# A change to a kernel

A Trainium2 kernel in raw Bass. Each change is traced through the code before it is run; then its result is given, and at the end why.

## The inputs

From the reference program:

~~~python
D_MODEL = 1024
BATCH = 1
SEQ = 256
DEPTH = 2
N_MEM = 256
HEAD_DIM = 64
ROPE_THETA = 500000.0
ROPE_FRACTION = 4
RMS_EPS = 1e-6
NEG_INF = -1e30
TINY = 1e-20
DSA_HEADS = 8
DSA_IDX_HEADS = 8
DSA_IDX_DIM = 32
DSA_TOPK = 256
DSA_QBLOCK = 128
MOBA_HEADS = 8
MOBA_BLOCK = 256
MOBA_TOPK = 3
MOBA_QBLOCK = 32
NSA_HEADS = 16
NSA_GROUPS = 4
NSA_CMP_LEN = 32
NSA_CMP_STRIDE = 16
NSA_SEL_LEN = 64
NSA_SEL_TOPK = 16
NSA_WINDOW = 512
NSA_QBLOCK = 32
NSA_FORCE = 1e4
MEM_HEADS = 4
MEM_HEAD_DIM = 128
D_FF = ((8 * D_MODEL + 3 * 256 - 1) // (3 * 256)) * 256
AB_SIZES = (DSA_HEADS * HEAD_DIM, HEAD_DIM, HEAD_DIM, DSA_IDX_HEADS * DSA_IDX_DIM, DSA_IDX_DIM, DSA_IDX_HEADS, MOBA_HEADS * HEAD_DIM, MOBA_HEADS * HEAD_DIM, MOBA_HEADS * HEAD_DIM)
AB_WIDTH = sum(AB_SIZES)
AB_MIX_WIDTH = (DSA_HEADS + MOBA_HEADS) * HEAD_DIM
C_SIZES = (NSA_HEADS * HEAD_DIM,) + (NSA_GROUPS * HEAD_DIM,) * 6 + (NSA_HEADS * 3,)
C_WIDTH = sum(C_SIZES)
C_MIX_WIDTH = NSA_HEADS * HEAD_DIM
def setup_inputs(seed=0):
    out = dict(first_inputs(seed))
    for name, value in second_inputs(seed + 1).items():
        if name != "x":
            out[name + "_2"] = value
    return out
def setup_inputs(seed=0):
    import zlib
    import numpy as np
    out = dict(_drawn_inputs(seed))
    spreads = {}
    factors = {'norm_mem': 8.0,
     'norm_mem_src': 7.384,
     'dsa_q_norm': 8.0,
     'dsa_k_norm': 8.0,
     'moba_q_norm': 8.0,
     'moba_k_norm': 8.0,
     'nsa_q_norm': 8.0,
     'nsa_kcmp_norm': 8.0,
     'nsa_ksel_norm': 8.0,
     'nsa_kwin_norm': 8.0,
     'nsa_cmp_pos_k': 7.731,
     'mem_q_norm': 8.0,
     'mem_k_norm': 8.0,
     'gm_ln_b_2': 20.39,
     'mla_q_norm_g_2': 8.0,
     'mla_kv_norm_g_2': 4.918,
     'hg_norm_g_2': 23.431,
     'ffn_norm_g_2': 3.654,
     'gm_ln_g_2': 8.0,
     'gm_b_s_2': 2.682,
     'ff_conv_b_2': 8.0}
    for name, (base, spread) in spreads.items():
        noise = np.random.default_rng([zlib.crc32(name.encode()), seed]).standard_normal(out[name].shape)
        drawn = base * np.exp(spread * noise) if base else spread * noise
        out[name] = jnp.asarray(drawn.astype(out[name].dtype))
    for name, factor in factors.items():
        out[name] = (out[name] * factor).astype(out[name].dtype)
    return out
~~~

## The kernel

This version passes the check below. Parts that the changes do not touch are left out, as marked.

~~~python
from contextlib import ExitStack
import numpy as np
import concourse.bass as bass
from concourse import mybir
F32 = mybir.dt.float32
I32 = mybir.dt.int32
ALU = mybir.AluOpType
ACT = mybir.ActivationFunctionType
AX_X = mybir.AxisListType.X
P = 128
TOK = 256
TT = TOK // P
D = 1024
DK = D // P
HD = 64
# ... lines 16 to 24 left out
MEM_HEADS, MEM_DIM = 4, 128
# ... lines 26 to 37 left out
HALVES = (slice(0, P), slice(P, TOK))
class Linear:
    def __init__(self, name, kind, K, N, freer):
        self.name, self.kind, self.K, self.N, self.freer = name, kind, K, N, freer
def ffn_tail(tag):
    return [Linear("up" + tag, "S", DK, 2 * FT, "dve"), Linear("down" + tag, "S", FT, DK, "dve")]
def make_plan():
# ... lines 45 to 65 left out
        else:
            plan += [Linear("hg_f", "S", DK, 8, "act"), Linear("hg_q", "S", DK, 8, "dve"),
                     Linear("hg_v", "T", DK, 8, "dve"),
                     Linear("hg_g", "F", DK, 8, "act"), Linear("hg_o", "F", DK, DK, "dve")]
        plan += [Linear(f"cup{i}", "S", DK, 2 * FT, "dve"), Linear(f"cdown{i}", "S", FT, DK, "dve")]
    tile = group = pairs = 0
    freed = {"dve": 0, "act": 0}
    who, used, counts = [], [], [0, 0]
    for lin in plan:
        lin.tile0, lin.g0 = tile, group
        n = {"F": lin.N, "T": 2 * -(-lin.N // 4), "S": 0, "V": TT, "W": 1}[lin.kind]
        places = [[SPARE] if lin.name[:5] in ("memk0", "memk1", "memva") or lin.name in LATENT else [(group + i) % 2] for i in range(n)]
        engines = [lin.freer] * n
        if lin.kind == "V":
            lin.panels = [(tile + 4 * lin.K * p, group + TT + p - 1) for p in range(1, lin.N // 4)]
            places += [PANEL] * len(lin.panels)
            engines += ["dve"] * len(lin.panels)
        if lin.kind == "S":
            grows = lin.grows = lin.K < lin.N or lin.name.startswith("hg")
            if lin.name.startswith("hg"):
                lin.units = [("half", (0, 1))] if lin.name == "hg_f" else []
                lin.units += [("pair", (n, n + 1)) for n in range(2 * len(lin.units), lin.N, 2)]
            elif lin.name.startswith("gm_u"):
                lin.units = [("pair", (n, n + 1)) if n in GM_PAIRED else ("one", (n + e,))
                             for n in range(0, lin.N, 2) for e in range(1 if n in GM_PAIRED else 2)]
# ... lines 91 to 96 left out
            else:
                lin.units = [("pair", (n, n + 1)) for n in range(0, lin.N - TAIL, 2)]
                lin.units.append(("tail", tuple(range(lin.N - TAIL, lin.N))))
# ... lines 100 to 105 left out
            for kind, ns in lin.units:
                for n in ns:
                    lin.at[n] = group + len(places)
                    if kind != "pair":
                        places.append([(group + len(places)) % 2])
# ... lines 111 to 119 left out
        lin.groups = len(places)
        for engine, place in zip(engines, places):
# ... lines 122 to 126 left out
    last, waits = {}, []
    for g, place in enumerate(used):
        need = {}
        for bank in place:
# ... lines 131 to 144 left out
PLAN, FREER, TILES, USED, BANK_WAITS = make_plan()
# ... lines 146 to 175 left out
NORM_NSA = (NSA_HEADS + 2 * NSA_GROUPS) * HD
# ... lines 177 to 187 left out
HID, TM, QT = 0, 5632, 11008
QRT, KT, KWT, OT, PB, PT, MEMS = QT + 2048, QT + 4096, QT + 6144, QT + 7168, QT + 9216, QT + 10752, QT + 11776
ARENA = MEMS + 2 * DK * TOK
def build(nc, stream, adaw_d, crow_d, xin, memin, cols_d, rows_d, gmrows_d, gmws_d, cmpw_d, consts_d, pos_d, out_d):
    with ExitStack() as ctx:
# ... lines 193 to 208 left out
        stat = sb("stat", [P, 7, 56])
        att_s = sb("att_s", [P, 3, 3, 2])
        pair01 = ctx.enter_context(nc.psum_tensor("pair01", [P, 2, 512], F32))
# ... lines 212 to 214 left out
        banks = [pair01[:, 0, :], pair01[:, 1, :], *singles, pair56[:, 0, :], pair56[:, 1, :], bank7]
# ... lines 216 to 221 left out
        def sem(name):
            if name not in sems:
                sems[name] = ctx.enter_context(nc.semaphore(name))
            return sems[name]
# ... lines 226 to 243 left out
        tm = view(TM, TT, 2688)
# ... lines 245 to 249 left out
        memT, mT = view(MEMS, DK, TOK), view(MEMS + DK * TOK, DK, TOK)
# ... lines 251 to 294 left out
        def add_units(tag, pairs, make):
            first = len(units)
# ... lines 297 to 351 left out
        U_MEM0 = add_units("mem0", 2, mem_unit)
        U_NSA = [add_units("nsa", 8, nsa_units(kind)) for kind in range(3)]
        U_MEM1 = add_units("mem1", 2, mem_unit)
# ... lines 355 to 423 left out
        for lin in PLAN.values():
# ... lines 425 to 446 left out
        def _(pool):
# ... lines 448 to 486 left out
            pool.wait_ge(sem("freed_dve"), FREER[PLAN["hg_q"].g0 + PLAN["hg_q"].groups - 1][1])
# ... lines 488 to 493 left out
        def _(pe):
            seen, released = [0], [0]
            def mm(out, lhsT, rhs, start, stop):
                return nc.tensor.matmul(out, lhsT, rhs, start=start, stop=stop)
            def tile(t, n=1):
                d = t // SLAB
                while seen[0] <= d:
                    pe.wait_ge(sem(f"slab_in{seen[0] % RING}"), 16 * (seen[0] // RING + 1))
                    seen[0] += 1
                at = t % (RING * SLAB) * P
                return ring[:, at:at + n * P]
            def release(ins, free, t):
                n = t // SLAB - released[0]
                if n > 0 and free:
                    ins.then_inc(sem("slab_used"), n)
                    released[0] += n
            def bank_free(g):
                for engine, n in BANK_WAITS[g].items():
                    if engine == "dve" and n in HALF_FREED:
                        pe.wait_ge(sem("x_half"), HALF_FREED[n])
                    else:
                        pe.wait_ge(sem("freed_" + engine), n)
            def linear(name, moving, ready=None, after=None, norm=None, head=0):
# ... lines 517 to 519 left out
                def whole(n):
# ... lines 521 to 527 left out
                    last.then_inc(sem("mm_done"), 1)
                def half(n, first, i):
# ... lines 530 to 540 left out
                    if i == 1:
                        last.then_inc(sem("mm_done"), 1)
# ... lines 543 to 555 left out
                elif lin.kind == "T":
                    for p in range(0, lin.N, 4):
                        w = min(4, lin.N - p)
                        for tt in range(TT):
# ... lines 560 to 566 left out
                            last.then_inc(sem("mm_done"), 1)
# ... lines 568 to 571 left out
            def panels(name, ready):
                lin = PLAN[name]
                t, g = lin.tile0, lin.g0
                for tt in range(TT):
# ... lines 576 to 581 left out
                    last.then_inc(sem("mm_done"), 1)
                for u, (t, g) in enumerate(lin.panels):
# ... lines 584 to 601 left out
                    product(5, 1, lambda j: h[:, 2 * j + 1, HALVES[0]], given(0, 1)).then_inc(sem("panel_first"), 1)
                    if u == 0:
                        pe.wait_ge(sem("moving_summed"), MOVING_SUMS[name] + 1)
                    else:
                        pe.wait_ge(sem("freed_dve"), FREER[g - 1][1])
# ... lines 607 to 611 left out
                    product(3, 0, lambda j: h[:, 2 * j + 1, HALVES[1]], summed(3)).then_inc(sem("mm_done"), 1)
            def seven(name, moving, sums, ready, sums_done, norm=None, after=None):
# ... lines 614 to 626 left out
                def whole(t, g):
# ... lines 628 to 631 left out
                    last.then_inc(sem("mm_done"), 1)
                def pair(p, t, g):
# ... lines 634 to 672 left out
                    ins.then_inc(sem("mm_done"), 1)
                p = 0
                for kind, ns in lin.units:
# ... lines 676 to 682 left out
                    else:
                        for i in range(TT):
                            for at in range(len(ns)):
# ... lines 686 to 688 left out
                                elif kind == "tail":
                                    bank = banks[LATE[at]]
                                    if at == 0:
                                        pe.wait_ge(sem("freed_dve"), FREER[g - 1][1])
                                        before = lambda: norm_sum(norm, 0)
                                last = half(at, i, t + at * lin.K, bank, kind == "half", before)
                                if i == 1:
                                    last.then_inc(sem("mm_done"), 1)
# ... lines 697 to 708 left out
            def norm_sum(name, i):
# ... lines 710 to 715 left out
                mm(out, ones, h[:, DK - 1, HALVES[i]], False, True).then_inc(sem("sum_done"), 1)
# ... lines 717 to 732 left out
            def turns(name, ready=None, value=1):
                first, jobs = turn_sets[name]
# ... lines 735 to 742 left out
            def memory_products(i):
                emitted = [0]
                def more():
# ... lines 746 to 748 left out
                    tt, k = divmod(n % (2 * DK), DK)
                    g, w = lin.g0 + tt, lin.N
                    if n == 0:
                        pe.wait_ge(sem("mT_done"), i + 1)
                    if k == 0:
                        bank_free(g)
                    last = mm(banks[SPARE][:, 0:w * P], mT[:, k, tt * P:tt * P + P], tile(lin.tile0 + k * w, w),
                              k == 0, k == DK - 1)
                    release(last, tt == 0 and k == 0, lin.tile0)
                    if k == DK - 1:
                        last.then_inc(sem("mm_done"), 1)
                return more
            def latent_products(n):
# ... lines 762 to 764 left out
                t, g = lin.tile0, lin.g0 + max(n - 2, 0)
                bank_free(g)
                if n < 2:
                    for m in range(lin.N):
                        for k in range(lin.K):
                            last = mm(banks[SPARE][:, m * TOK:m * TOK + TOK], tile(t + m * lin.K + k),
                                      (ckvT if n else cqT[:, k, :]), k == 0, k == lin.K - 1)
                else:
                    last = mm(banks[SPARE][:, :], ckvT[:, HALVES[n - 2]], tile(t, 4), True, True)
                last.then_inc(sem("mm_done"), 1)
            def latent_read(u):
                if u == U_MLA[0] + 3 * TT:
                    pe.wait_ge(sem("freed_act"), FREER[PLAN["mla_knc"].g0][1])
# ... lines 778 to 785 stand in the diff
                        operands(u)
                    if u >= 2:
                        pe.wait_ge(sem("scores_read"), u - 1)
                    for e in range(2):
                        parts = un["s"][e]
                        for i, (q, k) in enumerate(parts):
                            ins = mm(spair[u % 2][:, e, 0:un["nk"]], q, k, i == 0, i == len(parts) - 1)
                    ins.then_inc(sem("scores_done"), 1)
                def turn_p(u):
# ... lines 795 to 797 left out
                    if u > behind:
                        pe.wait_ge(sem("pT_copied"), u - behind)
                    tb = banks[TB[u % 2 * behind]]
                    if nk < P:
                        for e in range(2):
                            ins = mm(tb[0:nk, e * TOK:e * TOK + P], pb[:, u % 3, e, 0:nk], ident, True, True)
# ... lines 804 to 809 left out
                def values(u):
                    un = units[u]
                    kp = min(un["nk"], P)
                    if u == U_MLA[0] + 2 * TT:
                        pe.wait_ge(sem("freed_act"), FREER[PLAN["mla_vb"].g0 + TT - 1][1])
                    pe.wait_ge(sem("pT_copied"), u + 1)
                    if u >= 2:
                        pe.wait_ge(sem("o_read"), u - 1)
                    ob = banks[OB[u % 2]]
                    for e in range(2):
                        vs = un["v"][e]
                        out = ob[HD * e:HD * e + HD, 0:P] if un["dv"] == HD else ob[:, e * P:e * P + P]
                        for kt, v in enumerate(vs):
                            ins = mm(out, v, pT[0:kp, u % 2, 2 * e + kt, :], kt == 0, kt == len(vs) - 1)
                    ins.then_inc(sem("o_done"), 1)
                scores(first)
                for i in range(first, last_unit + 3):
                    if i + 1 < last_unit:
                        scores(i + 1)
                    if between is not None:
                        between(i - first)
                    if behind and first <= i - 2 < last_unit:
                        turn_p(i - 2)
                    if i - 3 >= first:
                        values(i - 3)
                    if not behind and first <= i - 2 < last_unit:
                        turn_p(i - 2)
            def down(name, norm):
                def ready(at, k, half):
                    if name in ("down0", "down1"):
                        if k:
                            pe.wait_ge(sem("hid_up"), (FT - 1) * int(name[-1]) + k)
                        else:
                            pe.wait_ge(sem("freed_dve"), FREER[PLAN["up" + name[-1]].g0 + 1][1])
                    else:
                        pe.wait_ge(sem("hid_done"), FT * int(name[-1]) + k + 1)
                seven(name, lambda k: hid[:, k, :], downT, ready, MOVING_SUMS[name] + len(PLAN[name].ktiles), norm)
            def ffn(i, norm):
                ready = h_ready(f"ffn{i}")
                seven(f"up{i}", lambda k: h[:, k, :], upT[i],
                      lambda at, k, half: at is not None and ready(at, k, half),
                      MOVING_SUMS[f"up{i}"] + 1)
# ... lines 852 to 863 stand in the diff
                pe.wait_ge(sem("ones_set"), 1)
                for n, k in enumerate((0, 1, 4, 5)):
                    pe.wait_ge(sem("first_added"), n // 2 + 1)
                    last = mm(banks[SUMB][:, 0:TOK], ones, h[:, k, :], n == 0, n == 3)
                last.then_inc(sem("sum_done"), 1)
                pe.wait_ge(sem("const_in"), 16)
                def idx_batch(b):
                    if b >= 1:
                        pe.wait_ge(sem("idx_relu"), 2 * b)
                    for i in range(2):
                        for a in range(2):
                            r = 32 * (2 * (b % 2) + a)
                            last = mm(banks[SB[a]][:, i * TOK:i * TOK + TOK], qrT[r:r + 32, i, b // 2 * P:b // 2 * P + P],
# ... lines 877 to 879 left out
                def ab_between(group):
                    if group == 1:
                        for k in range(DK):
                            norm_part("mem", k)
                    if group == 2:
                        turns("idx", "idx_rope")
                    if group == 3:
                        pe.wait_ge(sem("turn_copied"), turn_sets["idx"][0] + 2)
                    if 3 <= group < 7:
                        idx_batch(group - 3)
                    if group in (5, 7, 9):
                        turns(f"ab{group // 2 - 2}", "ab_rope", group // 2 - 1)
                linear("ab_in", lambda k: h[:, k, :], first_ready, ab_between)
# ... lines 893 to 895 left out
                pe.wait_ge(sem("freed_dve"), FREER[lin.g0 + lin.groups - 1][1])
# ... lines 897 to 946 left out
                pe.wait_ge(sem("freed_dve"), FREER[lin.g0 + lin.groups - 1][1])
# ... lines 948 to 955 left out
                for i in range(LAYERS2):
# ... lines 957 to 979 left out
                    elif i % 3 == 1:
# ... lines 981 to 996 left out
                        pe.wait_ge(sem("freed_dve"), FREER[g][1])
                        pe.wait_ge(sem("freed_act"), FREER[PLAN["mla_knb"].g0 + 1][1])
# ... lines 999 to 1099 left out
        def _(act):
            seq = [0]
            def link(ins):
                seq[0] += 1
                ins.then_inc(sem("act_chain"), 1)
                act.wait_ge(sem("act_chain"), seq[0])
# ... lines 1106 to 1111 left out
            def whole_squares(name, src, dst):
# ... lines 1113 to 1116 left out
                for k in range(DK):
                    if name == "mix0" and k == DK // 2:
                        act.wait_ge(sem("x_in2"), 16)
                    nc.scalar.activation(dst[:, k, :], src[:, k, :], ACT.Square).then_inc(sem("sq_done"), 1)
                root(name, slice(0, TOK), 0)
            def first_copy(g, e):
                act.wait_ge(sem("mm_done"), g + 1)
                nc.scalar.copy(e[:, 7, :], banks[USED[g][0]][:, 0:P]).then_inc(sem("first_copied"), 1)
            def squares(name, shift=None, ebuf=None):
                lin = PLAN[SOURCE[name]]
                late = lin.g0 + lin.groups - DK
                for k in range(DK - TAIL):
# ... lines 1129 to 1131 left out
                    act.wait_ge(sem("freed_dve"), FREER[g][1])
                    nc.scalar.activation(h[:, k, :], x[:, k, :], ACT.Square).then_inc(sem("sq_done"), 1)
                for i in range(TT):
                    for n in range(TAIL):
# ... lines 1136 to 1138 left out
                        else:
                            act.wait_ge(sem("freed_dve"), FREER[late + k][1])
# ... lines 1141 to 1147 left out
            def turn_copies(name):
                first, jobs = turn_sets[name]
# ... lines 1150 to 1154 left out
            def memory_out(i, n):
                lin = PLAN[f"memk{i}" if n < 2 else f"memva{i}"]
                g, c, w = lin.g0 + n % 2, 512 * (n // 2), lin.N * P
                act.wait_ge(sem("mm_done"), g + 1)
                nc.scalar.copy(tm[:, n % 2, c:c + w], banks[SPARE][:, 0:w]).then_inc(sem("freed_act"), 1)
            def attention(first, last_unit, between=None):
                def probs(u):
                    un = units[u]
                    act.wait_ge(sem("max_done"), u + 1)
                    for e in range(2):
                        p = pb[:, u % 3, e, 0:un["nk"]]
                        ins = nc.scalar.activation(p, p, ACT.Exp, bias=att_s[:, u % 3, 0, e:e + 1],
                                                   accum_out=att_s[:, u % 3, 1, e:e + 1])
                    ins.then_inc(sem("exp_done"), 1)
                def copy_p(u):
                    un = units[u]
                    nk = un["nk"]
                    act.wait_ge(sem("pT_done"), u + 1)
                    if u >= 2:
                        act.wait_ge(sem("o_done"), u - 1)
                    tb = banks[TB[0 if between is not None else u % 2]]
                    if nk == TOK:
                        ins = nc.scalar.copy(pT[:, u % 2, :, :].rearrange("p a q -> p (a q)"), tb[:, :])
                    else:
                        kp = min(nk, P)
                        ins = nc.scalar.copy(pT[0:kp, u % 2, 0:4:2, :],
                                             tb[0:kp, :].rearrange("p (a q) -> p a q", a=4)[:, 0:4:2, :])
                    ins.then_inc(sem("pT_copied"), 1)
                for i in range(first, last_unit + 2):
                    if i < last_unit:
                        probs(i)
                    if i - 2 >= first:
                        copy_p(i - 2)
                    if between is not None:
                        between(i - first)
            def roots(before, value, src, n, scale, after):
                act.wait_ge(sem(before), value)
                nc.scalar.activation(src, src, ACT.Sqrt, bias=EPS_COL[0:n], scale=scale).then_inc(sem(after), 1)
            def gates(name, ebuf):
                lin = PLAN[name]
                act.wait_ge(sem("mm_done"), lin.g0 + 1)
                nc.scalar.activation(hid[:, 0, :], banks[USED[lin.g0][0]][:, 0:TOK], ACT.Silu
                                     ).then_inc(sem("freed_act"), 1)
                for t in range(1, FT):
                    first_copy(lin.g0 + 1 + t, ebuf[:, t % 2])
                    act.wait_ge(sem("freed_dve"), FREER[lin.g0 + 1 + t][1])
                    nc.scalar.activation(hid[:, t, :], ebuf[:, t % 2, 0:2, :].rearrange("p a q -> p (a q)"), ACT.Silu
                                         ).then_inc(sem("gated"), 1)
            def conv(i):
# ... lines 1204 to 1206 left out
                def first_tap(t, w):
# ... lines 1208 to 1210 left out
                    if t in paired:
                        act.wait_ge(sem("freed_dve"), FREER[paired[t]][1])
                        e = list(paired).index(t) % 2
                        source = high[:, e, 2 * w:2 * w + 2, :].rearrange("p a q -> p (a q)")
                    else:
                        act.wait_ge(sem("mm_done"), lin.at[n] + 1)
                        source = banks[USED[lin.at[n]][0]][:, 0:TOK]
# ... lines 1218 to 1220 left out
                def gate(t):
                    if t in paired:
                        act.wait_ge(sem("pair_tapped"), 2 * (tapped + list(paired).index(t)) + 1)
                    else:
                        act.wait_ge(sem("freed_dve"), FREER[lin.at[t]][1])
# ... lines 1226 to 1228 left out
                        first_copy(paired[t], high[:, list(paired).index(t) % 2])
                    if t >= 1:
                        gate(t - 1)
                    if t < FT:
                        first_tap(t, 0)
                        first_tap(t, 1)
            EPS_COL = stat[:, 0, 0:1]
            def memory_keys(i):
# ... lines 1237 to 1243 stand in the diff
            def body():
                act.wait_ge(sem("eps_done"), 1)
                nc.scalar.activation(stat[:, 0, 1:2], EPS_COL, ACT.Square)
                whole_squares("mix0", x, h)
                whole_squares("mem", memT, mT)
                act.wait_ge(sem("cols_in"), 16)
                act.wait_ge(sem("crow_in"), 16)
                nc.scalar.activation(crow[:, :], crow[:, :], ACT.Silu).then_inc(sem("c_done"), 1)
# ... lines 1252 to 1263 left out
                def ab_roots(i):
                    roots("ab_sums", i + 1, stat[:, 1, 0:TT * AB_PARTS[i][1]], P, 1.0 / HD, "ab_root")
# ... lines 1266 to 1309 left out
                for i in range(LAYERS2):
                    if i % 3 == 0:
# ... lines 1312 to 1314 left out
                        for t in range(TT):
                            act.wait_ge(sem("mm_done"), lin.g0 + t + 1)
                            nc.scalar.activation(gm_v[:, t, 0:512], banks[USED[lin.g0 + t][0]][:, :], gelu,
                                                 accum_out=stat[:, 3, 4 * t:4 * t + 1]).then_inc(sem("freed_act"), 1)
                        for u, (_, g) in enumerate(lin.panels):
                            act.wait_ge(sem("panel_first"), len(lin.panels) * n3 + u + 1)
                            nc.scalar.copy(wide[:, 7, :], banks[5][:, 0:TOK]).then_inc(sem("first_copied"), 1)
                            act.wait_ge(sem("freed_dve"), FREER[g][1])
                            for t in range(TT):
                                at = 4 * t + u + 1
                                nc.scalar.activation(
                                    gm_v[:, t, 512 * (u + 1):512 * (u + 2)].rearrange("p (a q) -> p a q", a=2),
                                    wide[:, t:4:2, :], gelu, accum_out=stat[:, 3, at:at + 1]).then_inc(sem("gm_gelu"), 1)
# ... lines 1328 to 1340 left out
                        for kind, ns in lin.units:
                            g = lin.at[ns[0]] if kind == "one" else lin.pairs[p][2]
                            if kind == "one":
                                act.wait_ge(sem("mm_done"), g + 1)
                                nc.scalar.activation(gm_u[:, ns[0], :], banks[USED[g][0]][:, 0:TOK], gelu
                                                     ).then_inc(sem("freed_act"), 1)
                            else:
                                e = high[:, p % 2]
                                first_copy(g, e)
                                act.wait_ge(sem("freed_dve"), FREER[g][1])
# ... lines 1351 to 1358 left out
                    elif i % 3 == 1:
# ... lines 1360 to 1363 left out
                        def heads_out(name, dst, first):
                            lin = PLAN[name]
                            for n in range(lin.N):
                                act.wait_ge(sem("mm_done"), lin.g0 + n + 1)
# ... lines 1368 to 1376 left out
                        def latent_out(n):
# ... lines 1378 to 1380 left out
                            act.wait_ge(sem("mm_done"), g + 1)
# ... lines 1382 to 1384 left out
                    else:
# ... lines 1386 to 1389 left out
                        for t in range(2):
                            act.wait_ge(sem("mm_done"), lin.at[t] + 1)
                            nc.scalar.activation(hg_b[:, t, :], banks[USED[lin.at[t]][0]][:, 0:TOK],
                                                 ACT.Sigmoid).then_inc(sem("freed_act"), 1)
                        for p, (ns, _, g) in enumerate(lin.pairs):
                            e = hg_E[:, p % 2]
                            first_copy(g, e)
                            act.wait_ge(sem("freed_dve"), FREER[g][1])
# ... lines 1398 to 1403 left out
                        for p, (_, _, g) in enumerate(PLAN["hg_q"].pairs):
                            if p >= 1:
                                act.wait_ge(sem("freed_dve"), FREER[g - 1][1])
                            first_copy(g, hg_E[:, (p + 1) % 2])
                        lin = PLAN["hg_g"]
                        def gate_out(t):
                            act.wait_ge(sem("mm_done"), lin.g0 + t + 1)
                            nc.scalar.copy(hg_g[:, t, :], banks[(lin.g0 + t) % 2][:, 0:TOK]
                                           ).then_inc(sem("freed_act"), 1)
                        def gates_silu(t):
                            act.wait_ge(sem("freed_act"), FREER[lin.g0 + t + 3][1])
# ... lines 1415 to 1442 left out
        def _(dve):
            seq = [0]
            def link(ins):
                seq[0] += 1
                ins.then_inc(sem("dve_chain"), 1)
                dve.wait_ge(sem("dve_chain"), seq[0])
            V = nc.vector
            def normalise(name, gain, i):
                cols = HALVES[i]
                dve.wait_ge(sem("root_done"), ROOTS[name] + i + 1)
                V.reciprocal(rstd[:, 1, cols], rstd[:, 0, cols]).then_inc(sem("rstd_read"), 1)
# ... lines 1454 to 1463 left out
            def residual(name, norm, gain, gate=None, between=None, ebuf=None, between_halves=None):
# ... lines 1465 to 1489 left out
                                        ).then_inc(sem("freed_dve"), 1)
# ... lines 1491 to 1495 left out
                        ins.then_inc(sem("freed_dve"), 1)
# ... lines 1497 to 1500 left out
                for n in range(DK - TAIL if lin.kind != "S" else 0):
                    dve.wait_ge(sem("mm_done"), lin.g0 + n + 1)
                    add(n, slice(0, TOK)).then_inc(sem("freed_dve"), 1)
# ... lines 1504 to 1507 left out
                for i in range(TT):
                    for n in range(DK - TAIL, DK):
                        if i == 0:
                            dve.wait_ge(sem("half_done"), TAILS[norm] + n - (DK - TAIL) + 1)
                            add(n, HALVES[0]).then_inc(sem("x_half"), 1)
                            if n == DK - TAIL:
                                add_squares(n - 1, slice(0, TOK), n)
                        else:
                            dve.wait_ge(sem("mm_done"), tail + n + 1)
                            add(n, HALVES[1]).then_inc(sem("freed_dve"), 1)
# ... lines 1518 to 1522 left out
            def weight_sum(base, w, own, m):
# ... lines 1524 to 1533 left out
                def part(i, a, b):
                    at = (base + i * w + a) % turn * P
                    return ring[:, at:at + (b - a) * P].rearrange("p (j q) -> p j q", q=P)
# ... lines 1537 to 1547 left out
            def up_weights():
# ... lines 1549 to 1551 left out
                if q >= 2:
                    dve.wait_ge(sem("mm_done"), UP_PAIRS[q - 2][1] + 1)
# ... lines 1554 to 1559 left out
            def down_weights(name):
# ... lines 1561 to 1565 left out
                if q:
                    dve.wait_ge(sem("down_read" if r < 3 else "mm_done"), 3 * (q - 1) + r + 1 if r < 3 else DOWN_GROUP[q - 1])
# ... lines 1568 to 1586 left out
            def evacuate(name, dst, after=None):
                lin = PLAN[name]
                for n in range(lin.groups):
                    g = lin.g0 + n
                    dve.wait_ge(sem("mm_done"), g + 1)
                    if lin.kind == "T":
                        w = min(4, lin.N - n // 2 * 4) * P
                        V.tensor_copy(dst(n % 2, n // 2 * 512, w), banks[g % 2][:, 0:w]).then_inc(sem("freed_dve"), 1)
                    else:
                        V.tensor_copy(dst(n), banks[g % 2][:, 0:TOK]).then_inc(sem("freed_dve"), 1)
                    if after is not None:
                        after(n)
            def head_sums(name, src, heads, dim, sq, sums, signal):
                lin = PLAN[name]
                dve.wait_ge(sem("freed_dve"), FREER[lin.g0 + lin.groups - 1][1])
# ... lines 1602 to 1630 left out
            def attention(first, last_unit, between=None):
                def maxima(u):
# ... lines 1633 to 1645 left out
                    ins.then_inc(sem("scores_read"), 1)
                    dve.wait_ge(sem("scores_read"), u + 1)
                    V.tensor_reduce(att_s[:, u % 3, 0, :], p, AX_X, ALU.max, negate=True).then_inc(sem("max_done"), 1)
# ... lines 1649 to 1660 left out
                def outputs(u):
# ... lines 1662 to 1664 left out
                    src = ob[:, 0:P] if un["dv"] == HD else ob[:, 0:TOK].rearrange("p (e q) -> p e q", e=2)
# ... lines 1666 to 1680 left out
            def up_tiles(i, early=None):
# ... lines 1682 to 1686 left out
                dve.wait_ge(sem("mm_done"), lin.g0 + 2)
                dve.wait_ge(sem("freed_act"), FREER[lin.g0][1])
                V.tensor_tensor(hid[:, 0, :], banks[USED[lin.g0 + 1][0]][:, 0:TOK], hid[:, 0, :], ALU.mult
                                ).then_inc(sem("freed_dve"), 1)
                ada_tile()
                def gated(t):
# ... lines 1693 to 1696 left out
                    if w:
                        dve.wait_ge(sem("hid_up"), (FT - 1) * i + t)
                        dve.wait_ge(sem("freed_dve"), FREER[lin.g0 + 1][1])
# ... lines 1700 to 1708 left out
                    combined(lin.g0 + 1 + t, ebuf[:, t % 2]).then_inc(sem("freed_dve"), 1)
# ... lines 1710 to 1716 left out
            def conv(i):
# ... lines 1718 to 1728 left out
                def gated(t):
                    if t in paired:
                        dve.wait_ge(sem("pair_tapped"), 2 * (tapped + list(paired).index(t)) + 2)
                    else:
                        dve.wait_ge(sem("freed_dve"), FREER[lin.at[FT + t]][1])
# ... lines 1734 to 1745 left out
                        combined(paired[t], e).then_inc(sem("freed_dve"), 1)
# ... lines 1747 to 1752 left out
                            taps(t, w, banks[USED[lin.at[t + FT * w]][0]], "freed_dve")
# ... lines 1754 to 1778 left out
            def ada_tiles(counts):
                def between(n):
                    for _ in range(counts[n]):
                        ada_tile()
                return between
            def modulation(i, part):
                dve.wait_ge(sem("ada_done"), ADA_T * (i + 1))
                raw = mod[:, i, 3 * DK * part:3 * DK * (part + 1)]
                f = fin[:, part, :]
                V.tensor_scalar(f[:, 0:8], raw[:, 16:24], 1.0, None, ALU.add)
                gain = col(f"mix2_{i}" if part == 0 else f"ffn2_{i}", 0, DK)
                link(V.scalar_tensor_tensor(f[:, 8:16], raw[:, 8:16], 1.0, gain, ALU.add, ALU.mult))
            def memory(i, out):
                q0, k0 = rowt[:, 0:MEM_DIM], rowt[:, MEM_DIM:2 * MEM_DIM]
                sq = view(HID, TT, 512)
                def gain(row):
                    return row.unsqueeze(1).broadcast_to([P, MEM_HEADS, MEM_DIM])
                def part(name, c0, row, sums, sum_sig, root_sig, done):
                    src = tm[:, :, c0:c0 + 512]
                    lin = PLAN[name]
                    dve.wait_ge(sem("freed_" + lin.freer), FREER[lin.g0 + lin.groups - 1][1])
                    link(V.tensor_tensor(sq, src, src, ALU.mult))
                    V.tensor_reduce(sums, sq.rearrange("p t (h d) -> p (t h) d", d=MEM_DIM), AX_X, ALU.add
                                    ).then_inc(sem(sum_sig), 1)
                    dve.wait_ge(sem(root_sig), i + 1)
                    link(V.reciprocal(sums, sums))
                    for t in range(TT):
                        v = src[:, t].rearrange("p (h d) -> p h d", d=MEM_DIM)
                        link(V.tensor_tensor(v, v, sums[:, t * MEM_HEADS:(t + 1) * MEM_HEADS].unsqueeze(2)
                                             .broadcast_to([P, MEM_HEADS, MEM_DIM]), ALU.mult))
                        ins = V.tensor_tensor(v, v, gain(row), ALU.mult)
                    ins.then_inc(sem(done), 1)
# ... lines 1811 to 1822 stand in the diff
                V.memset(stat[:, 0, 0:1], EPS).then_inc(sem("eps_done"), 1)
                V.memset(ones, 1.0).then_inc(sem("ones_set"), 1)
                for n, k in enumerate((0, 4)):
                    dve.wait_ge(sem("sq_done"), SQUARES["mix0"] + k + 4)
                    V.tensor_tensor(h[:, k:k + 2, :], h[:, k:k + 2, :], h[:, k + 2:k + 4, :], ALU.add
                                    ).then_inc(sem("first_added"), 1)
                dve.wait_ge(sem("gain_in"), 16)
                dve.wait_ge(sem("x_in"), 16)
                dve.wait_ge(sem("x_in2"), 16)
                dve.wait_ge(sem("root_done"), ROOTS["mix0"] + 1)
                for i in range(TT):
                    ins = V.reciprocal(rstd[:, 1, HALVES[i]], rstd[:, 0, HALVES[i]])
# ... lines 1835 to 1839 left out
                    for k in range(DK):
                        V.scalar_tensor_tensor(h[:, k, HALVES[i]], x[:, k, HALVES[i]], col("norm_mix0", k),
                                               rstd[:, 1, HALVES[i]], ALU.mult, ALU.mult).then_inc(sem("h_done"), 1)
# ... lines 1843 to 1845 left out
                link(V.tensor_copy(stat[:, 3, 0:2 * TT], posi[:, :]))
                r2 = rtmp[:, 3, :, :]
                for t in range(TT):
                    V.tensor_scalar(r2[:, t, 0:12], freq[:, 0:12], stat[:, 3, t:t + 1], None, ALU.mult)
                    link(V.tensor_scalar(r2[:, t, 12:44], freq[:, 12:44], stat[:, 3, TT + t:TT + t + 1], None,
# ... lines 1851 to 1873 left out
                def memory_norm():
# ... lines 1875 to 1877 left out
                    V.reciprocal(rstd[:, 1, :], rstd[:, 0, :]).then_inc(sem("rstd_read"), 1)
# ... lines 1879 to 1883 left out
                def heads_normed(part, c0, heads, row, sums_sig, root_sig, value, scratch):
                    sums = stat[:, 1, 0:TT * heads]
                    src = tm[:, :, c0:c0 + heads * HD]
                    sq = view(scratch, TT, heads * HD)
# ... lines 1888 to 1930 left out
                def panels(group):
                    lin = PLAN["ab_in"]
                    dve.wait_ge(sem("freed_dve"), FREER[lin.g0 + group][1])
# ... lines 1934 to 1982 left out
                def windows():
                    first, jobs = turn_sets["nsa_c"]
                    dve.wait_ge(sem("turn_copied"), first + len(jobs))
# ... lines 1986 to 1995 left out
                def compressed():
# ... lines 1997 to 2006 left out
                    gain = rowt[0:rows, NORM_NSA:NORM_NSA + HD]
# ... lines 2008 to 2010 left out
                def panels(group):
                    dve.wait_ge(sem("freed_dve"), FREER[PLAN["nsa_in"].g0 + group][1])
# ... lines 2013 to 2024 left out
                    if group == 8:
                        dve.wait_ge(sem("kcmp_turned"), 1)
                        V.tensor_copy(kcmpT, banks[SB[0]][:, 256:256 + rows]).then_inc(sem("kcmp_done"), 1)
                        first, jobs = turn_sets["nsa_q"]
                        dve.wait_ge(sem("turn_copied"), first + len(jobs))
# ... lines 2030 to 2033 left out
                dve.wait_ge(sem("freed_dve"), FREER[lin.g0 + lin.groups - 1][1])
# ... lines 2035 to 2049 left out
                for i in range(LAYERS2):
                    gate, gain = fin[:, 0, 0:DK], fin[:, 1, DK:2 * DK]
                    modulation(i, 1)
                    if i % 3 == 0:
# ... lines 2054 to 2059 left out
                        def panel_out(u, g):
# ... lines 2061 to 2071 left out
                            dve.wait_ge(sem("mm_done"), g + 1)
                            V.tensor_tensor(wide[:, 1:3, :], last, wide[:, 5:7, :], ALU.add
                                            ).then_inc(sem("freed_dve"), 1)
# ... lines 2075 to 2085 left out
                        dve.wait_ge(sem("freed_act"), FREER[lin.g0 + TT - 1][1])
# ... lines 2087 to 2112 left out
                        def gated(m):
# ... lines 2114 to 2117 left out
                            else:
                                dve.wait_ge(sem("freed_act"), FREER[lin.at[2 * m + 1]][1])
# ... lines 2120 to 2128 left out
                            combined(g, high[:, p % 2]).then_inc(sem("freed_dve"), 1)
# ... lines 2130 to 2144 left out
                    elif i % 3 == 1:
                        sums = stat[:, 1, 0:2 * TT]
                        sq = view(HID + 1024, TT, 384)
                        dve.wait_ge(sem("rows_in"), 16 * 8)
                        for w, (name, a, b) in enumerate((("mla_q", 0, MLA_QR), ("mla_kv", MLA_QR, 384))):
                            lin = PLAN[name]
                            for t in range(TT):
                                dve.wait_ge(sem("mm_done"), lin.g0 + t + 1)
                                V.tensor_copy(tm[:, t, a:a + 256], banks[(lin.g0 + t) % 2][:, 0:256]
                                              ).then_inc(sem("freed_dve"), 1)
                                dve.wait_ge(sem("freed_dve"), FREER[lin.g0 + t][1])
# ... lines 2156 to 2172 left out
                        dve.wait_ge(sem("freed_dve"), FREER[PLAN["mla_qr"].g0 + 1][1])
# ... lines 2174 to 2178 left out
                    else:
# ... lines 2180 to 2205 left out
                        for t in range(2):
                            dve.wait_ge(sem("freed_act"), FREER[lin.at[t]][1])
                            forget(t)
                        for p, (_, _, g) in enumerate(lin.pairs):
                            combined(g, hg_E[:, p % 2]).then_inc(sem("freed_dve"), 1)
# ... lines 2211 to 2218 left out
                                          e[:, 0:4, :].rearrange("p s q -> p (s q)")).then_inc(sem("freed_dve"), 1)
# ... lines 2220 to 2268 left out
                        def values_out(g):
                            dve.wait_ge(sem("mm_done"), lin.g0 + g + 1)
                            V.tensor_copy(hg_v[:, g % 2, g // 2 * 512:g // 2 * 512 + 512],
                                          banks[(lin.g0 + g) % 2][:, :]).then_inc(sem("freed_dve"), 1)
# ... lines 2273 to 2341 left out
        lin = PLAN[name]
# ... lines 2343 to 2403 left out
    both = lambda v: np.concatenate([v, v], axis=0)
# ... lines 2405 to 2448 left out
~~~

## The check

Each version is built for the chip and then run in the instruction-level simulator with its race detector on. The run must end, and the outputs must be finite and agree with the reference within bounds. A version can fail by a data race, a semaphore race, a deadlock, NaN or inf, wrong values, a read of memory that it has not written, or a refusal by the build. The simulator fills memory that was never written with NaN and refuses most reads of bytes that still belong to an earlier tile. The race detector takes semaphore waits and drains, with what follows from them, as order. Queue order serves between TensorE's matmuls and transposes, except in the row-tile case below; on another engine it does not order a compute instruction's write after an earlier compute instruction's read, whatever the distance. It also counts as data races, when nothing orders them, two engines on one PSUM bank and 32-partition quadrant, reads included; two matmuls from different row tiles of one tiling mode into one bank and quadrant; and two Pool instructions in which different Q7 cores both read or both write the same 16 partitions, the cores being counted from each operand's start partition. A wait on an engine's compute instruction covers its earlier compute instructions. Most reads of SBUF or PSUM bytes last written under another tensor's name are refused, padding included.

## Change 1, to the kernel above

~~~diff
--- before.py
+++ after.py
@@ -778,8 +778,9 @@
             def memory_read(i):
                 lin = PLAN[f"memva{i}"]
                 pe.wait_ge(sem("freed_act"), FREER[lin.g0 + lin.groups - 1][1])
-            def attention(first, last_unit, between=None, operands=None):
-                behind = 1 if between is None else 0
+            def attention(first, last_unit, between=None, operands=None, behind=None):
+                if behind is None:
+                    behind = 1 if between is None else 0
                 def scores(u):
                     un = units[u]
                     if operands is not None:
@@ -852,12 +853,27 @@
                 down(f"down{i}", norm)
             def memory(i, norm):
                 linear(f"memq{i}", lambda k: h[:, k, :], h_ready(f"mem{i}", "T"))
-                linear(f"memvb{i}", lambda k: mT[:, k, :])
+                lin = PLAN[f"memvb{i}"]
+                def values(first, end):
+                    for n in range(first, end):
+                        tt, k = divmod(n, DK)
+                        if k == 0:
+                            bank_free(lin.g0 + tt)
+                        last = mm(banks[(lin.g0 + tt) % 2][:, 0:lin.N * P], mT[:, k, HALVES[tt]],
+                                  tile(lin.tile0 + k * lin.N, lin.N), k == 0, k == DK - 1)
+                        release(last, n == 0, lin.tile0)
+                        if k == DK - 1:
+                            last.then_inc(sem("mm_done"), 1)
+                def between(n):
+                    if n == 0:
+                        values(DK + 3, TT * DK)
+                    if n == 3:
+                        pe.wait_ge(sem("freed_dve"), FREER[lin.g0 + TT - 1][1])
+                values(0, DK)
                 turns(f"memq{i}", "memq_normed", i + 1)
+                values(DK, DK + 3)
                 pe.wait_ge(sem("turn_copied"), turn_sets[f"memq{i}"][0] + 2)
-                lin = PLAN[f"memvb{i}"]
-                pe.wait_ge(sem("freed_dve"), FREER[lin.g0 + lin.groups - 1][1])
-                attention(*(U_MEM0, U_MEM1)[i])
+                attention(*(U_MEM0, U_MEM1)[i], between, behind=1)
                 pe.wait_ge(sem("o_read"), (U_MEM0, U_MEM1)[i][1])
                 linear(f"memo{i}", lambda k: oT[:, k, :], norm=norm)
             def body():
@@ -1237,7 +1253,9 @@
                 roots("memk_sums", i + 1, stat[:, 1, 0:TT * MEM_HEADS], P, 1.0 / MEM_DIM, "memk_root")
                 turn_copies(f"memk{i}")
             def memory(i, norm):
-                roots("memq_sums", i + 1, stat[:, 2, 0:TT * MEM_HEADS], P, 1.0 / MEM_DIM, "memq_root")
+                for t in range(TT):
+                    roots("memq_sums", TT * i + t + 1, stat[:, 2, t * MEM_HEADS:(t + 1) * MEM_HEADS], P,
+                          1.0 / MEM_DIM, "memq_root")
                 turn_copies(f"memq{i}")
                 attention(*(U_MEM0, U_MEM1)[i])
                 squares(norm)
@@ -1811,12 +1829,29 @@
                 dve.wait_ge(sem("rows_in"), 16 * (3 if i == 0 else 7))
                 part(f"memk{i}", 0, k0, stat[:, 1, 0:TT * MEM_HEADS], "memk_sums", "memk_root", "memk_normed")
                 out()
-                evacuate(f"memq{i}", lambda t, c, w: tm[:, t, 1024 + c:1024 + c + w])
-                part(f"memq{i}", 1024, q0, stat[:, 2, 0:TT * MEM_HEADS], "memq_sums", "memq_root", "memq_normed")
+                lin = PLAN[f"memq{i}"]
+                for t in range(TT):
+                    dve.wait_ge(sem("mm_done"), lin.g0 + t + 1)
+                    V.tensor_copy(tm[:, t, 1024:1536], banks[(lin.g0 + t) % 2][:, :]).then_inc(sem("freed_dve"), 1)
+                    dve.wait_ge(sem("freed_dve"), FREER[lin.g0 + t][1])
+                    src, sums = tm[:, t, 1024:1536], stat[:, 2, t * MEM_HEADS:(t + 1) * MEM_HEADS]
+                    v = src.rearrange("p (h d) -> p h d", d=MEM_DIM)
+                    link(V.tensor_tensor(sq[:, t, :], src, src, ALU.mult))
+                    V.tensor_reduce(sums, sq[:, t, :].rearrange("p (h d) -> p h d", d=MEM_DIM), AX_X, ALU.add
+                                    ).then_inc(sem("memq_sums"), 1)
+                    dve.wait_ge(sem("memq_root"), TT * i + t + 1)
+                    link(V.reciprocal(sums, sums))
+                    link(V.tensor_tensor(v, v, sums.unsqueeze(2).broadcast_to([P, MEM_HEADS, MEM_DIM]), ALU.mult))
+                    ins = V.tensor_tensor(v, v, gain(q0), ALU.mult)
+                ins.then_inc(sem("memq_normed"), 1)
                 dve.wait_ge(sem("memq_normed"), i + 1)
                 V.engine_nop().then_inc(sem("rows_used1" if i == 0 else "rows_used3"), 1)
-                evacuate(f"memvb{i}", lambda t, c, w: tm[:, t, 768 + c:768 + c + w])
-                attention(*(U_MEM0, U_MEM1)[i])
+                lin = PLAN[f"memvb{i}"]
+                def late_values(t):
+                    dve.wait_ge(sem("mm_done"), lin.g0 + t + 1)
+                    V.tensor_copy(tm[:, t, 768:1024], banks[(lin.g0 + t) % 2][:, 0:TOK]).then_inc(sem("freed_dve"), 1)
+                late_values(0)
+                attention(*(U_MEM0, U_MEM1)[i], lambda n: late_values(1) if n == 1 else None)
                 residual(f"memo{i}", f"ffn{i}", col(f"norm_ffn{i}", 0, DK), between_halves=up_weights)
             def body():
                 link(V.memset(stat[:, :, :], 0.0))
~~~

### Trace

1. Hunks in order.
 - PE `attention` gains a `behind` argument. Unset, it keeps its old value: 1 without `between`, 0 with it.
 - PE `memory`: `linear("memvb…")` becomes `values(first, end)`, 16 matmuls into `banks[(lin.g0 + tt) % 2]`. Matmuls 0 to 7 come before `turns`, 8 to 10 after it, and 11 to 15 inside attention at `between(0)`. The `freed_dve` wait moves from before attention to `between(3)`. Attention runs with `behind=1`.
 - ACT `memory`: one root over 8 sums becomes two over 4. `memq_sums` is awaited at 2i+1 and 2i+2.
 - DVE `memory`: `evacuate` and `part` for memq become a loop over t. The memvb evacuation becomes `late_values(0)` before attention and `late_values(1)` at its step 1.

2. Do the memq semaphores count right? Layer 0: DVE raises `memq_sums` to 1, then waits `memq_root` ≥ 1; t=1 gives 2 and 2. Layer 1 gives 3 and 4. ACT waits `TT * i + t + 1`, the same numbers, and each `roots` call raises `memq_root` once. `memq_normed` still rises once per layer, on the last multiply. The counts close.

3. Is the new DVE chain ordered? The copy to `tm[:, t, 1024:1536]` is awaited through `freed_dve` before its square. The square is linked before the reduce, the reduce precedes the root wait, and the reciprocal and first multiply are linked. The last multiply of t=0 carries no signal. The increment on t=1's multiply covers it, because a wait on an engine's compute instruction covers its earlier compute instructions. `sums` is [P,4], broadcast to [P,4,128], which matches `v`. The `sq` rows are distinct for t=0 and t=1, and memk's reduce of `sq` precedes later links that were awaited.

4. Can the early memvb deadlock? `values(0, DK)` calls `bank_free(lin.g0)`, which needs an earlier release of that bank; the nearest is a memq copy. DVE makes both memq copies without needing `turns`, since it waits only on memq's `mm_done` and on ACT's roots. `values(DK, DK+3)` follows `turns`, which waits for `memq_normed`, issued after both copies. No cycle appears.

5. Are the tiles and accumulation right? At n=11, divmod gives tt=1, k=3, and the tile is `lin.tile0 + 3 * lin.N`. Both tt use the same tiles. `release` fires only at n=0 with `lin.tile0`, so memvb's own slabs are kept until a later linear. k=0 starts and k=7 stops each group. For tt=1 the group opens at n=8 and stays open across the start of attention.

6. Are V operands ready? `values(first)` in attention runs at i=first+3. `between(3)` comes before it in that trip and waits `FREER[lin.g0 + 1]`. DVE reaches `late_values(1)` at its step 1, and PE raises the second `mm_done` at `between(0)`, before anything that depends on DVE step 1. The data dependency of V closes, and no deadlock follows.

7. Is the second transpose bank free? `behind=1` uses `TB[u % 2]`. ACT passes no `between`, so it reads `TB[u % 2]` too. The new between writes only one of banks 0 and 1, not SPARE, so the two engines agree.

8. Do the score matmuls meet banks 0 and 1? The order on PE is: n=0..7, turns, n=8..10, `turn_copied` wait, `scores(first)`, `scores(first+1)`, then `between(0)` with n=11..15. `if u >= 2` makes scores wait only for `scores_read` of earlier units. No `freed_dve` wait on memvb's banks stands before either call now.

9. Which banks are they? `spair[u % 2][:, e, 0:un["nk"]]` takes a three-dimensional tensor per parity. The PSUM tensors with that shape that the printed lines show are `pair01`, declared `[P, 2, 512]`, and `pair56`, in `banks = [pair01[:, 0, :], pair01[:, 1, :], *singles, pair56[:, 0, :], pair56[:, 1, :], bank7]`. The definition of `spair` is left out. A single bank seen as two halves of 256 would also fit the index.

10. Other lines bear on it. The old attention halves TB whenever `between` is given, and `memory_products` and `latent_products` go to `banks[SPARE]`, not to banks 0 and 1. That fits an attention in which all eight banks are taken: four for scores, two OB, two TB. If banks 0 and 1 were idle, giving up a transpose bank would serve little. The reading `spair` = `pair01` and `pair56` is therefore the more likely one, though not proved.

11. Follow that reading. Two successive units take both parities, so one of `scores(first)` and `scores(first+1)` writes banks 0 and 1. `late_values(0)` reads bank `lin.g0 % 2` on DVE after `memq_normed`. PE reaches scores after ACT's turn copies, which also follow `memq_normed`. Nothing orders the DVE read against the score write, because the removed `freed_dve` wait was what did so. The Trainium skill's PSUM page says engines must be separated by bank and quadrant, so different columns give no safety.

12. The same reading damages data. The memvb group of tt=1 is open with k=0..2 in its bank. A score matmul with start set overwrites columns 0:256 there, and n=11..15 then add to scores. Maxima on DVE would also read that bank while PE adds to it.

13. Under the other reading, with `spair` clear of banks 0 and 1, the open group shares no bank with scores, and steps 2 to 7 leave nothing open. The idx batches on `banks[SB[a]]` during `ab_in` show only that SB avoids banks 0 and 1. They do not settle what both members of `spair` are.

14. Weighing: semaphore counts, shapes and V readiness close. The riskiest access is the score write issued before memvb's banks are released. With `pair01` as a score pair, the unordered PE write against the DVE read is met first. The forecast is a data race, held with moderate confidence because the definition of `spair` is left out.

Verdict before the run: it fails with a data race (chance of passing: 42 in 100).

### Result

The version failed with a data race.

~~~text
PsumBankConflict: PSUM bank conflict (core 0): PE WRITE(pair01) and the earlier DVE READ(pair01) both use PSUM bank 0, partitions 0-31, and nothing orders them: the earlier instruction is DVE instruction #356 and engine PE is only synchronized with DVE instructions through #354.
Prior Instruction I-14480 : DVE TensorCopy wait:S[mm_done]>=25 out=[dt.float32@arena_set+6400:[[26880, 128], [1, 256]]] in=[dt.float32@pair01_set:[[1024, 128], [1, 256]]]  update:S[freed_dve]++1
Current Instruction I-1118 :  PE Matmult wait:S[scores_read]>=16 out=[dt.float32@pair01_set:[[1024, 128], [1, 256]]] in=[dt.float32@arena_set+15104:[[26880, 128], [1, 256]], dt.float32@arena_set+11136:[[26880, 128], [1, 128]]] start_tensor_calc=True stop_tensor_calc=True tile_size=(128, 128) tile_position=(0, 0) 
~~~

## Trying a fix

Steps 8 to 12 found this fault. Current is the PE score matmul of unit 17 (`scores_read` ≥ 16) writing `pair01`; prior is DVE #356, the TensorCopy of `late_values(0)` (`mm_done` ≥ 25). PE knows DVE through #354. The removed `freed_dve` wait set it off. Step 12's open group in bank 1 needs the same cure.

~~~diff
--- before.py
+++ after.py
@@ -865,8 +865,7 @@
                         if k == DK - 1:
                             last.then_inc(sem("mm_done"), 1)
-                def between(n):
-                    if n == 0:
+                def operands(u):
+                    if u == (U_MEM0, U_MEM1)[i][0] + 1:
                         values(DK + 3, TT * DK)
-                    if n == 3:
                         pe.wait_ge(sem("freed_dve"), FREER[lin.g0 + TT - 1][1])
                 values(0, DK)
@@ -874,5 +873,5 @@
                 values(DK, DK + 3)
                 pe.wait_ge(sem("turn_copied"), turn_sets[f"memq{i}"][0] + 2)
-                attention(*(U_MEM0, U_MEM1)[i], between, behind=1)
+                attention(*(U_MEM0, U_MEM1)[i], operands=operands, behind=1)
                 pe.wait_ge(sem("o_read"), (U_MEM0, U_MEM1)[i][1])
                 linear(f"memo{i}", lambda k: oT[:, k, :], norm=norm)
@@ -1852,5 +1851,6 @@
                     V.tensor_copy(tm[:, t, 768:1024], banks[(lin.g0 + t) % 2][:, 0:TOK]).then_inc(sem("freed_dve"), 1)
                 late_values(0)
-                attention(*(U_MEM0, U_MEM1)[i], lambda n: late_values(1) if n == 1 else None)
+                late_values(1)
+                attention(*(U_MEM0, U_MEM1)[i])
                 residual(f"memo{i}", f"ffn{i}", col(f"norm_ffn{i}", 0, DK), between_halves=up_weights)
             def body():
~~~

The first score unit likely uses `pair56`; the second, in `pair01`, now follows the last five value matmuls and a wait for both DVE copies. Those copies precede DVE attention and need only `mm_done`, so no cycle appears. The same wait covers the later V reads. The remaining risk is unit parity in layer 1 or a left-out line: `U_MEM1` must also start on an even unit, which the pair counts suggest. Passing is likely. Chance of passing: 88 in 100.

The patched version passed the check.

The run confirms that no reported fault remains; it does not prove any of the three hunks alone, and the patched version was not run on a chip. The patch cures the fault: both memvb copies now precede the second unit's scores. It gives up the overlap of the last five value matmuls and the second copy with later attention steps, and leaves `behind=1` without effect there. The forecast's `pair56` and even start of `U_MEM1` rest on left-out lines.

## Why change 1 failed

The deciding rule is the check's: two engines on one PSUM bank and 32-partition quadrant need an order, reads included. The Trainium skill's PSUM page gives the same rule by bank and quadrant and says that a same-moment collision raises an error and spoils data. Before the change, the `freed_dve` wait on memvb's last group stood ahead of `attention` and protected both banks. A chip is exposed whenever the accesses overlap (not run).

The trace in hindsight. The verdict before the run was right. Step 11 decided it; steps 9 and 10 reached the score pair by inference, because the definition of `spair` is left out, and the message confirms `pair01`. Step 4's "waits only on memq's `mm_done` and on ACT's roots" is false: the DVE loop also waits `freed_dve` and `dve_chain`, both raised by DVE itself, so its conclusion stands. Step 4's nearest release (`BANK_WAITS`) and step 13's claim about SB rest on left-out lines. Step 12's second fault recounts as group 25, 25 % 2 = bank 1. No run showed its damage; the patched version closes and evacuates that group before the second unit's scores.

To carry over. When work is moved across the start of an attention loop, check each bank it still holds against the score banks, and find a surviving wait, on its evacuation or on something ordered after it, before the first score matmul that writes that bank.
